# A change to a kernel

A Trainium2 kernel in raw Bass. Each change is traced through the code before it is run; then its result is given, and at the end why.

## The inputs

From the reference program:

~~~python
D_MODEL = 2048
BATCH = 1
SEQ = 256
DEPTH = 2
DEC_BATCH = 8
DEC_SEQ = 4
PAST_LEN = 2048
PAGE_SIZE = 128
N_MIXERS = 2
N_HG = (DEPTH + 1) // 2
N_GLA = DEPTH // 2
HG_KEY = 128
HG_HEADS = D_MODEL // HG_KEY
HG_VAL = D_MODEL // HG_HEADS
HG_DIM = HG_HEADS * HG_KEY
GLA_HEADS = 4
GLA_KEY_DIM = D_MODEL // 2
GLA_VAL_DIM = D_MODEL
GLA_KEY = GLA_KEY_DIM // GLA_HEADS
GLA_VAL = GLA_VAL_DIM // GLA_HEADS
GLA_RANK = 16
GLA_GATE_NORM = 16.0
GLA_IN = 2 * GLA_KEY_DIM + 2 * GLA_VAL_DIM + GLA_RANK
D_FF = 4 * D_MODEL
CHUNK = 64
ALPHA = (2.0 * DEPTH) ** 0.25
BETA = (8.0 * DEPTH) ** -0.25
EPS = 1e-5
kernel_name = "hgrn2_gla_adaln_deepnorm_step"
_drawn_inputs = setup_inputs
def setup_inputs(seed: int = 0) -> dict:
    key = jax.random.key(seed)
    ks = jax.random.split(key, 32)
    nrm = lambda k, shape, s: jax.random.normal(k, shape, jnp.float32) * s
    d_sc = D_MODEL ** -0.5
    hg_w_in = jnp.concatenate([
        nrm(ks[0], (N_HG, D_MODEL, HG_DIM), d_sc),
        nrm(ks[1], (N_HG, D_MODEL, HG_DIM), d_sc),
        nrm(ks[2], (N_HG, D_MODEL, HG_DIM), d_sc * BETA),
        nrm(ks[3], (N_HG, D_MODEL, HG_DIM), d_sc)], -1)
    gla_w_in = jnp.concatenate([
        nrm(ks[4], (N_GLA, D_MODEL, GLA_KEY_DIM), d_sc),
        nrm(ks[5], (N_GLA, D_MODEL, GLA_KEY_DIM), d_sc),
        nrm(ks[6], (N_GLA, D_MODEL, GLA_VAL_DIM), d_sc * BETA),
        nrm(ks[7], (N_GLA, D_MODEL, GLA_VAL_DIM), d_sc),
        nrm(ks[8], (N_GLA, D_MODEL, GLA_RANK), d_sc)], -1)
    return {
        "x_prompt": nrm(ks[9], (BATCH, SEQ, D_MODEL), 1.0),
        "x_sample": nrm(ks[10], (DEC_BATCH, DEC_SEQ, D_MODEL), 1.0),
        "state_hgrn": nrm(ks[11], (N_HG, DEC_BATCH, HG_HEADS, HG_KEY, HG_VAL), 0.5),
        "state_gla": nrm(ks[12], (N_GLA, DEC_BATCH, GLA_HEADS, GLA_KEY, GLA_VAL), 0.5),
        "c_prompt": nrm(ks[13], (BATCH, D_MODEL), 1.0),
        "c_sample": nrm(ks[14], (DEC_BATCH, D_MODEL), 1.0),
        "w_ada": nrm(ks[15], (DEPTH, D_MODEL, 6 * D_MODEL), d_sc * 0.5),
        "b_ada": nrm(ks[16], (DEPTH, 6 * D_MODEL), 0.02),
        "ln_w": 1.0 + nrm(ks[17], (DEPTH, 2, D_MODEL), 0.02),
        "ln_b": nrm(ks[18], (DEPTH, 2, D_MODEL), 0.02),
        "hg_w_in": hg_w_in,
        "hg_lb_raw": nrm(ks[19], (N_HG, HG_DIM), 0.5),
        "hg_norm_w": 1.0 + nrm(ks[20], (N_HG, HG_DIM), 0.02),
        "hg_w_out": nrm(ks[21], (N_HG, HG_DIM, D_MODEL), HG_DIM ** -0.5 * BETA),
        "gla_w_in": gla_w_in,
        "gla_w_gk2": nrm(ks[22], (N_GLA, GLA_RANK, GLA_KEY_DIM), GLA_RANK ** -0.5),
        "gla_b_gk": nrm(ks[23], (N_GLA, GLA_KEY_DIM), 0.1),
        "gla_norm_w": 1.0 + nrm(ks[24], (N_GLA, GLA_VAL_DIM), 0.02),
        "gla_w_out": nrm(ks[25], (N_GLA, GLA_VAL_DIM, D_MODEL), GLA_VAL_DIM ** -0.5 * BETA),
        "w_up": nrm(ks[26], (DEPTH, D_MODEL, D_FF), d_sc),
        "w_down": nrm(ks[27], (DEPTH, D_FF, D_MODEL), D_FF ** -0.5 * BETA),
    }
def setup_inputs(seed=0):
    import zlib
    import numpy as np
    out = dict(_drawn_inputs(seed))
    spreads = {}
    factors = {'hg_norm_w': 8.0, 'gla_norm_w': 8.0}
    for name, (base, spread) in spreads.items():
        noise = np.random.default_rng([zlib.crc32(name.encode()), seed]).standard_normal(out[name].shape)
        drawn = base * np.exp(spread * noise) if base else spread * noise
        out[name] = __import__('jax').numpy.asarray(drawn.astype(out[name].dtype))
    for name, factor in factors.items():
        out[name] = (out[name] * factor).astype(out[name].dtype)
    return out
~~~

## The kernel

This version passes the check below. Parts that the changes do not touch are left out, as marked.

~~~python
import numpy as np
import concourse.bass as bass
from concourse import mybir
F32 = mybir.dt.float32
F32R = mybir.dt.float32r
U8 = mybir.dt.uint8
ALU = mybir.AluOpType
ACT = mybir.ActivationFunctionType
P = 128
D = 2048
KB = D // P
TP, NB, TB = 256, 8, 4
TS = NB * TB
T = TP + TS
# ... lines 15 to 24 left out
RING = 8
# ... lines 26 to 28 left out
class Stage:
    def __init__(self, before, iters, steps, ada=None, emptied_by="", lead=0):
        self.before, self.iters, self.steps, self.lead = before, iters, steps, lead
        self.emptied_by = emptied_by
        self.emptied0 = {e: before.emptied0[e] + before.iters * before.emptied_by.count(e) if before else 0 for e in "AV"}
        self.ada = ada or {}
        self.n_ada = sum(self.ada.values())
        order = [("w", g) for g in range(min(AHEAD, steps))]
        a = 0
        for s in range(max(steps, 1)):
            for _ in range(self.ada.get(s, 0)):
# ... lines 40 to 47 left out
        self.p0 = before.p0 + before.iters * len(before.emptied_by) if before else 0
# ... lines 49 to 60 left out
    def first_ada(self, s):
        return sum(count for t, count in self.ada.items() if t < s)
    def emptied(self, n, p):
        e = self.emptied_by[p]
        return e, self.emptied0[e] + n * self.emptied_by.count(e) + self.emptied_by[:p + 1].count(e)
    def bank(self, p):
        return 2 * ((self.p0 + p) % 2)
    def bank_free(self, n, p):
        if p >= 2:
            return self.emptied(n, p - 2)
        st, p = self, p - 2
        if not isinstance(n, int) or n > 0:
            return self.emptied(n - 1, p + len(self.emptied_by))
        while p < 0:
            st = st.before
            if st is None or not st.emptied_by:
                return None
            p += len(st.emptied_by) * st.iters
        return st.emptied(p // len(st.emptied_by), p % len(st.emptied_by))
    def split_slot(self, g):
        return (self.w0 + g) % SPLIT
    def ring(self, n, kind, i):
        if kind == "lead":
            r = self.r0 + AHEAD + i
            return r % RING, r // RING + 1
        if kind == "w" and i >= self.steps:
            pos = self.per + i - self.steps
        else:
            pos = self.place[(kind, i)]
        if isinstance(n, int):
            r = self.r0 + n * self.per + pos
            if n or pos >= AHEAD:
                r += self.lead
            return r % RING, r // RING + 1
        r = self.r0 + self.lead + pos
        return r % RING, r // RING + 1 + n * (self.per // RING)
    def evicted(self, n, at):
        st, at = self, at - RING
        while at < 0:
            if isinstance(n, int) and n == 0:
                st = st.before
                if st is None:
                    return None
                n = st.iters - 1
            else:
                n = n - 1
            at += len(st.items(n))
        kind, i = st.items(n)[at]
        if kind == "w":
            return kind, st.tile(n, i)
# ... lines 111 to 117 stand in the diff
GLO = Stage(GLA, 1, 32, emptied_by="V" * 8)
MLP1 = Stage(GLO, 4, 64, emptied_by="A" * 8 + "V" * 8)
ADA_HG, ADA_HGO, ADA_LN0, ADA_MLP0, ADA_LOW = 5, 13, 15, 16, 20
OUT_ORDER = [(0, 0), (0, 1), (0, 2), (1, 0), (1, 1), (1, 2), (0, 3), (1, 3)] + [
    (p, t) for p in range(2, 8) for t in range(4)]
OUT_DONE = [6, 7] + [4 * p + 3 for p in range(2, 8)]
class Memory:
    def __init__(self, nc):
        self.nc = nc
        self.at = (nc.sbuf_base + 31) // 32 * 32
        self.top = nc.sbuf_usable_end
    def put(self, name, shape, dtype=F32, at=None):
        size = int(np.prod(shape[1:])) * (1 if dtype == U8 else 4)
        size = (size + 31) // 32 * 32
        start = self.at if at is None else at
        assert start + size <= self.top, (name, start + size - self.top)
        t = self.nc.alloc_sbuf_tensor_at(name, list(shape), dtype, offset=start)
        if at is None:
            self.at = start + size
        return t
    def scratch(self, regions, items):
        out, spots = {}, [list(r) for r in regions]
        sized = [(int(np.prod(i[1][1:])) * (1 if U8 in i else 4), i) for i in items]
        for size, (name, shape, *dtype) in sorted(sized, key=lambda si: -si[0]):
            size = (size + 31) // 32 * 32
            spot = min((s for s in spots if s[0] + size <= s[1]), key=lambda s: s[1] - s[0], default=None)
            assert spot, (name, size, [b - a for a, b in spots])
            out[name.split(".")[1]] = self.put(name.replace(".", "_"), shape, dtype[0] if dtype else F32, at=spot[0])
            spot[0] += size
        return out
def build_program(nc, A):
    mem = Memory(nc)
    raw = mem.put("raw", [P, RING, 1024])
    w_hi = mem.put("w_hi", [P, SPLIT, 4, 256], F32R)
    w_lo = mem.put("w_lo", [P, SPLIT, 4, 256], F32R)
    a_hi = mem.put("a_hi", [P, KB, T], F32R)
    a_lo = mem.put("a_lo", [P, KB, T], F32R)
    z = mem.put("z", [P, KB, T])
    mod_at = mem.at
    mod = mem.put("mod", [P, DEPTH, 6 * KB, NSEQ])
    ident = mem.put("ident", [P, P])
    ones = mem.put("ones", [P, P])
    masks = mem.put("masks", [P, 8, P], U8)
    bmask = mem.put("bmask", [P, NB])
    b_ada_at = mem.at
# ... lines 163 to 169 stand in the diff
    c1 = mem.put("c1", [P, KB, NSEQ])
    c0 = mem.put("c0", [P, KB, NSEQ])
    awb = mem.put("awb", [P, 2, KB])
    mu = mem.put("mu", [P, T])
    rstd_at = mem.at
    rstd = mem.put("rstd", [P, T])
    act0 = mem.at
    act_hi = mem.put("act_hi", [P, KB, T], F32R)
    act_lo = mem.put("act_lo", [P, KB, T], F32R)
    half, act1, end = act0 + KB * T * 4, mem.at, mem.top
    o_buf = mem.put("o_buf", [P, KB, T], at=act0)
    boot = mem.scratch([(act0, act1), (act1, end)], [
        ("boot.x", [P, 3, D]), ("boot.c", [P, D]), ("boot.rows", [P, 4, P]),
# ... lines 183 to 189 stand in the diff
    hg = mem.scratch([(half, act1), (act1, end)], common("hg") + [
        ("hg.v", [P, 2, T]), ("hg.g", [P, 2, T]), ("hg.att", [P, 2, 3, P]), ("hg.atts", [64, 2, TS]),
        ("hg.tm", [P, 2, 4, P]), ("hg.ts", [96, 4, P], F32R), ("hg.vsm", [96, 2, NB, P], F32R), ("hg.sq", [P, T]),
        ("hg.s0", [P, 2, NB, P]), ("hg.sp", [P, 2, P]), ("hg.ada", [P, 256])])
    gl = mem.scratch([(mod_at, mod_at + 6 * KB * NSEQ * 4), (c_t_at, rstd_at),
                      (b_ada_at, b_ada_at + DEPTH * 6 * KB * 4), (half, act1), (act1, end)],
                     [("gl.sp", [P, GLA_V]), ("gl.low", [P, T])] + common("gl") + [
        ("gl.v", [P, 4, T]), ("gl.g", [P, 4, T]), ("gl.att", [P, 3, P]), ("gl.atts", [64, TS]),
        ("gl.vt", [P, 2, GLA_V]), ("gl.kt", [P, 2, 2, P]), ("gl.vs", [96, GLA_V], F32R), ("gl.ks", [96, 2, P], F32R),
        ("gl.ksm", [96, 2, 2, P], F32R), ("gl.s0", [P, 4, 2, GLA_V]), ("gl.s1", [P, 2, 2, GLA_V]), ("gl.gk2", [P, 2, P]), ("gl.sel", [P, NB // 2, 2, TB])])
    gl_qz = gl["suf"][:, :, :].rearrange("p j t -> p (j t)").rearrange("p (j b q c) -> p j b q c", j=2, b=2, c=36)
    gl_qw = gl["suf"][:, :, :].rearrange("p j t -> p (j t)").rearrange("p (j b c) -> p j b c", j=2, b=2)
    gl_os = gl["v"][:, :, :].rearrange("p v t -> p (v t)")[:, 0:GLA_V]
    yout = mem.scratch([(act0, act1)], [("yout.y", [P, 3, D])])["y"]
    main = nc.alloc_psum_tensor("main", [P, 4, 512], F32)
    b4, b5, b6, b7 = (nc.alloc_psum_tensor(f"bank{i}", [P, 512], F32) for i in (4, 5, 6, 7))
    sems = {}
    def S(name):
        if name not in sems:
            sems[name] = nc.alloc_semaphore(name)
        return sems[name]
    raw_loaded = [S(f"raw_loaded{i}") for i in range(RING)]
    hi_ready = S("hi_ready")
    lo_ready = S("lo_ready")
    tile_done = S("tile_done")
    ada_used = S("ada_used")
    panel_read = {"A": S("panel_read_act"), "V": S("panel_read_dve")}
    act_step, dve_step, pool_step = S("act_step"), S("dve_step"), S("pool_step")
    ada_copied = S("ada_copied")
    ada_turned = S("ada_turned")
    mod_ready = S("mod_ready")
    boot_loaded, boot_set = S("boot_loaded"), S("boot_set")
    boot_turned, boot_read = S("boot_turned"), S("boot_read")
    c_exp, c_ready, lb_exp, lb_ready, lb_logs = S("c_exp"), S("c_ready"), S("lb_exp"), S("lb_ready"), S("lb_logs")
    a_float = S("a_float")
    a_sample = S("a_sample")
    a_high = S("a_high")
    a_ready = S("a_ready")
    act_high, act_ready = S("act_high"), S("act_ready")
    z_done = S("z_done")
    z_ready = S("z_ready")
    ln_sum, ln_mean, ln_centered = S("ln_sum"), S("ln_mean"), S("ln_centered")
    ln_parts, ln_parts_out = S("ln_parts"), S("ln_parts_out")
# ... lines 233 to 236 left out
    z_before = {HGO: 0, MLP0: 8, GLO: 8 + 8 * MLP0.iters, MLP1: 16 + 8 * MLP0.iters}
# ... lines 238 to 274 left out
    def panel(st, p, n=2):
        return main[:, st.bank(p):st.bank(p) + n, 0:T]
# ... lines 277 to 288 left out
    def mixer_stores(engine, i):
        if i == 0:
            mixer_stored(engine, H, HG_PAIRS, HG_PAIRS)
        elif i == 2:
            mixer_stored(engine, G, GLA_HEADS * NB // 2, GLA_HEADS * 2)
# ... lines 294 to 296 left out
    def _(sp):
        rows = boot["rows"]
        boots = [
# ... lines 300 to 310 left out
            (boot["x"][0:TS, 2, :], A["x_sample"].rearrange("b t d -> (b t) d")),
        ]
        assert len(boots) == BOOT_LOADS
        for dst, src in boots:
            sp.dma_start(dst, src).then_inc(boot_loaded, 16)
        def load(st, n, source):
            for at, (kind, i) in enumerate(st.items(n)):
                slot, _ = st.ring(n, kind, i)
                before = st.evicted(n, at)
# ... lines 320 to 333 left out
        def ada_tile(layer, kb, col):
            return w_ada[layer, kb * P:(kb + 1) * P, cols(col, ADA_W)]
# ... lines 336 to 339 left out
        def mlp_tile(layer):
            def source(n, kind, i):
# ... lines 342 to 345 left out
                if i < 32:
                    return weights(w_up[layer], i % 4 * 512, n * D + i // 4 * 256)
                return weights(w_down[layer], n * D + i % 4 * 512, (i // 4 - 8) * 256)
# ... lines 349 to 357 left out
        run(HG, hg_tile)
        run(HGO, out_tile(hg_out))
# ... lines 360 to 369 left out
    def _(pe):
        mm, turn = nc.tensor.matmul, nc.tensor.transpose
        def gemm(st, n, g, p, t, x_hi, x_lo, blocks=(0, 1), between=None):
# ... lines 373 to 389 left out
        def ada(st, n, i, kb, bank, col, first, kind="a"):
# ... lines 391 to 396 left out
        def ada_turn(count, places, src):
            pe.wait_ge(ada_copied, count)
            for i, place in enumerate(places):
                last = turn(place, src[:, i * P:(i + 1) * P], ident[:, :])
# ... lines 401 to 404 left out
        def turn_samples(bank, at, src, copies=3):
            for j in range(copies):
                last = mm(bank[32 * j:32 * j + 32, at:at + P], src, ident[:, :], start=True, stop=True,
                          skip_group_check=True, tile_position=(0, 32 * j))
            return last
        def sample_scores(at, lhs, rhs, start=True, stop=True):
            for j in range(2):
                mm(b6[32 * j:32 * j + 32, at:at + 32], lhs, rhs, start=start, stop=stop, skip_group_check=True,
                   tile_position=(0, 32 * j))
        def turn_group(parts):
# ... lines 415 to 417 left out
            for at, src, r in parts:
                last = turn(main[:, groups % 4, at:at + r], src, ident[0:r, 0:r])
# ... lines 420 to 425 left out
        for i in range(3):
            r = P if i < 2 else TS
# ... lines 428 to 430 left out
        for n in range(4):
            if n:
                pe.wait_ge(ada_copied, n)
            for i in range(KB):
                ada(ADA0, n, i, i, b5, 0, i == 0)
            if n:
                pe.wait_ge(mod_ready, n)
            ada_turn(n + 1, [b7[:, 0:P], b7[:, P:2 * P]], boot["ada"])
        def hg_level(n, L, prev):
# ... lines 440 to 442 left out
            if L == 0:
                pe.wait_ge(panel_read["V"], HG.emptied(n, 1)[1])
# ... lines 445 to 468 left out
        def hg_turn(pn, h):
            if h == 0:
                pe.wait_ge(H["kd_ready"], pn + 1)
                pe.wait_ge(panel_read["A"], HG.emptied(pn, 2)[1])
# ... lines 473 to 475 left out
            for j, (src, t) in enumerate([("v", 0), ("v", 1), ("k", 0), ("k", 1)]):
                src = hg["v"] if src == "v" else hg["x"][:, 1]
                last = turn(b6[:, j * P:(j + 1) * P], src[:, h, t * P:(t + 1) * P], ident[:, :])
            last.then_inc(H["turned"], 1)
        def hg_sample_turn(pn):
            pe.wait_ge(mod_ready, 5 + pn)
            for j, (src, h) in enumerate([("v", 0), ("v", 1), ("k", 0), ("k", 1)]):
                src = hg["v"] if src == "v" else hg["x"][:, 1]
                last = turn_samples(b7, j * P, src[:, h, TP:T])
# ... lines 485 to 530 left out
        def hg_step(n, s, own, prev):
# ... lines 532 to 547 left out
                    hg_sum(pn, 0)
                    hg_prompt_state(pn)
                elif s == 7:
                    hg_out_head(pn, 1)
                elif s == 8:
                    hg_sum(pn, 1)
                if 8 <= s <= 11:
                    hg_sample_state(pn, s - 8, ADA_HG + n)
            if own:
                if s in HG.ada:
                    first = HG.first_ada(s)
                    if first == 0 and prev:
                        pe.wait_ge(H["level_read"], 9 * n - 1)
                    for i in range(first, first + HG.ada[s]):
                        ada(HG, n, i, i, b5, 0, i == 0)
                if s >= 10:
                    hg_level(n, s - 10, prev)
                if s == 12:
                    if prev:
                        pe.wait_ge(H["ss_read"], 4 * n)
                    ada_turn(ADA_HG + n, [b7[:, 0:P], b7[:, P:2 * P]], hg["ada"])
        def hg_iteration(n, prev):
            for s in range(16):
                if s < 4 and isinstance(n, int):
                    pe.wait_ge(a_ready, s + 1)
                gemm(HG, n, s, s // 4, s % 4, a_hi, a_lo, between=lambda: hg_step(n, s, True, prev))
        def out_projection(st, tail, event, after=None):
            for s, (p, t) in enumerate(OUT_ORDER):
                if s < 6:
                    tail(2 * s)
                if s < 3 or s == 6:
                    pe.wait_ge(a_ready, 4 * event + t + 1)
                gemm(st, 0, s, p, t, a_hi, a_lo, between=lambda: [
                    tail(x) for x in ((2 * s + 1,) if s < 5 else (11, 12) if s == 5 else ())])
                if after:
                    after(s)
        def hgo_ada(s):
            if s in HGO.ada:
                first = HGO.first_ada(s)
                if first == 0:
                    pe.wait_ge(H["level_read"], 9 * HG_PAIRS - 1)
                for i in range(first, first + HGO.ada[s]):
                    ada(HGO, 0, i, i % KB, b5 if i < KB else b4, 0, i % KB == 0)
# ... lines 591 to 597 stand in the diff
            if filler:
                filler(0, 5)
            pe.wait_ge(ln_sum, i + 1)
            mm(b4[:, 0:T], ones[:, :], mu[:, :], start=True, stop=True).then_inc(ln_mean, 1)
            if filler:
                filler(5, RING)
            for c in range(4):
                pe.wait_ge(ln_squared, 4 * i + c + 1)
                for j in range(4):
                    last = mm(b5[32 * j:32 * j + 32, 0:T], ones[:, 0:32], ln["sq"][:, 4 * c + j, :], start=c == 0,
                              stop=c == 3, skip_group_check=True, tile_position=(0, 32 * j))
            last.then_inc(ln_parts, 1)
            pe.wait_ge(ln_parts_out, i + 1)
            mm(b4[:, 0:T], ones[:, :], rstd[:, :], start=True, stop=True).then_inc(ln_var, 1)
            if filler:
                filler(RING, KB)
        def ln0_ada(first, last):
            for i in range(first, last):
                ada(MLP0, 0, i, i, b6, 0, i == 0, kind="lead")
        def ln1_ada(first, last):
            if first == 0:
                pe.wait_ge(mod_ready, ADA_MLP0 + MLP0.iters - 1)
            for i in range(first, last):
                ada(LOW, 0, i, i, b6, 0, i == 0)
        def mlp(st, event, with_ada):
            for n in range(st.iters):
                for s in range(64):
                    if n == 0 and s < 4:
                        pe.wait_ge(a_ready, 4 * event + s + 1)
                    if 32 <= s < 36:
                        for kp in (1, 2):
                            pe.wait_ge(act_ready, act_base[event] + 8 * n + 2 * (s - 32) + kp)
# ... lines 630 to 636 stand in the diff
                            kb, c = divmod(i, 2)
                            ada(st, n, i, kb, b4, 256 * c, i == 0)
                    if with_ada and s == 52:
                        ada_turn(ADA_MLP0 + n, [b6[:, i * P:(i + 1) * P] for i in range(4)], mlp_b["ada"])
        hg_iteration(0, False)
        with pe.Fori(1, HG_PAIRS) as n:
            hg_iteration(n, True)
        out_projection(HGO, lambda s: hg_step(HG_PAIRS, s, False, True), 1, hgo_ada)
        layer_norm(0, 2, ln0_ada)
        pe.wait_ge(mod_ready, ADA_LN0 - 1)
        ada_turn(ADA_LN0, [b7[:, 0:P], b7[:, P:2 * P]], mlp_b["ada"])
        mlp(MLP0, 2, True)
        layer_norm(1, 3, ln1_ada)
        ada_turn(ADA_LOW, [b7[:, 0:P], b7[:, P:2 * P]], mlp_b["ada"])
        def gl_level(n, L, prev):
            x = gl["x"][:, L % 2]
            lhs, rhs = (gl["k"], gl["q"]) if L == 0 else (x, x)
            bank = b4 if L % 2 == 0 else b5
            if L == 0:
                pe.wait_ge(panel_read["A"], GLA.emptied(n, 1)[1])
                if prev:
                    pe.wait_ge(G["ss_read"], 8 * n)
                    pe.wait_ge(G["o_read"], 4 * n)
            else:
                pe.wait_ge(G["level_ready"], 8 * n + L)
            if L == 1 and prev:
                pe.wait_ge(G["rstd_ready"], n)
            if L >= 1:
                pe.wait_ge(G["level_read"], 9 * n + (L if L <= 2 else L - 1))
            if L <= 2:
                for j in range(2):
                    sample_scores(32 * L, lhs[:, j, TP:T], rhs[:, j, TP:T], j == 0, j == 1)
            tiles = [(slice(0, P), slice(P, TP))] if L == 8 else [(slice(t * P, (t + 1) * P),) * 2 for t in range(2)]
            for t, (rows_, cols_) in enumerate(tiles):
                for j in range(2):
                    last = mm(bank[:, t * P:(t + 1) * P], lhs[:, j, rows_], rhs[:, j, cols_], start=j == 0, stop=j == 1)
            last.then_inc(G["level_done"], 1)
        def gl_gate(n, j, prev):
            if j == 0:
                if prev:
                    pe.wait_ge(G["ps_read"], 2 * n)
                else:
                    pe.wait_ge(panel_read["A"], LOW.emptied(0, 0)[1])
# ... lines 680 to 818 left out
        mlp(MLP1, 5, False)
        layer_norm(3, None)
        for c in range(4):
            pe.wait_ge(y_ready, c + 1)
            for i in range(3):
                g = 3 * c + i
                r = P if i < 2 else TS
# ... lines 826 to 831 left out
    def _(act):
# ... lines 833 to 843 left out
        def split_h(e, first, src_sem=None, src_base=0, after_first=None):
            for c in range(4):
                if c == 1 and after_first:
                    after_first()
                if src_sem is not None:
# ... lines 849 to 870 left out
        for n in range(4):
# ... lines 872 to 874 left out
            F(boot["ada"][:, :], b5[:, 0:256], ACT.Copy).then_inc(ada_copied, 1)
        act.wait_ge(boot_turned, 15)
        for g in range(AHEAD):
            cast(HG, 0, g)
        act.wait_ge(h_terms, 1)
        split_h(0, 0)
        def silu_soft(M, x, src):
            step(F(x, src, ACT.Abs))
# ... lines 883 to 908 left out
        def head_rstd(M, wait, src, width):
            act.wait_ge(M["summed"], wait)
            step(F(rstd[:, :], src[:, 0:T], ACT.Ln, scale=1.0 / width, bias=eps[:, :]))
# ... lines 912 to 917 left out
        def hg_ada_copy(used, count, bank=b5):
# ... lines 919 to 921 left out
            F(hg["ada"][:, :], bank[:, 0:256], ACT.Copy).then_inc(ada_copied, 1)
        def hg_step(n, s, own, prev):
            pn = n - 1
            if prev:
                if s == 8 and not own:
                    hg_ada_copy(HGO.ada_tile(0, KB), ADA_HGO)
# ... lines 928 to 969 left out
            if own:
                if s == 5:
                    if prev:
                        act.wait_ge(H["s_turned"], pn + 1)
                    panel_done(HG, n, 3)
                    t1, t2 = hg["x"][:, 0], hg["x"][:, 1]
                    F(t1, panel(HG, 0), ACT.Copy).then_inc(panel_read["A"], 1)
                    act.wait_ge(panel_read["A"], HG.emptied(n, 0)[1])
# ... lines 978 to 980 left out
                    act.wait_ge(H["gate_lin"], n + 1)
                    for h in range(2):
                        last = F(hg["k"][:, h], t1[:, h], ACT.Exp, bias=lbv[:, 1, cols(2 * n + h, 1)])
                    last.then_inc(H["k_ready"], 1)
                    act.wait_ge(H["gate_mix"], n + 1)
                    step(F(hg["suf"][:, :, :], hg["suf"][:, :, :], ACT.Exp))
                    F(hg["suf"][:, :, :], hg["suf"][:, :, :], ACT.Ln, bias=ones[:, 0:1]).then_inc(H["gate_soft"], 1)
                elif s == 8:
                    hg_ada_copy(HG.ada_tile(n, KB), ADA_HG + n)
                    panel_done(HG, n, 7)
                    silu_soft(H, hg["q"][:, :, :], panel(HG, 1))
                elif s == 9:
                    silu_exp(H, 2 * n + 1, hg["q"][:, :, :])
                elif s == 12:
                    panel_done(HG, n, 11)
                    F(hg["v"][:, :, :], panel(HG, 2), ACT.Copy).then_inc(panel_read["A"], 1)
                if s >= 10:
                    level_exp(H, hg, n, s - 9)
        def hg_iteration(n, prev):
            for s in range(16):
                cast(HG, n, s + AHEAD)
                hg_step(n, s, True, prev)
            panel_done(HG, n, 15)
            if prev:
                act.wait_ge(H["o_ready"], 2 * n)
            silu_soft(H, hg["g"][:, :, :], panel(HG, 3))
        act.wait_ge(a_ready, 4)
        for h in range(2):
            hg_load(0, h)
        hg_iteration(0, False)
        tally.start("hg_act")
        with act.Fori(1, HG_PAIRS) as n:
            tally.at(n, 1)
            hg_iteration(n, True)
        tally.end(HG_PAIRS - 1)
        def out_projection(st, tail):
            act.wait_ge(tile_done, st.w0)
            for c in range(3):
                split_o(c)
            for s in range(32):
                cast(st, 0, s + AHEAD)
                for x in ((2 * s, 2 * s + 1) if s < 5 else (10, 11, 12, 13) if s == 5 else ()):
                    tail(x)
# ... lines 1024 to 1030 stand in the diff
        out_first(HGO)
        out_projection(HGO, lambda s: hg_step(HG_PAIRS, s, False, True))
        def filler_copy(used, count):
            act.wait_ge(ada_used, used)
            act.wait_ge(ada_turned, count - 1)
            F(mlp_b["ada"][:, 0:256], b6[:, 0:256], ACT.Copy).then_inc(ada_copied, 1)
        def layer_norm(i, e, after_first=None):
            mixer_stores(act, i)
            for c in range(4):
                act.wait_ge(ln_centered, 4 * i + c + 1)
                F(ln["sq"][:, 4 * c:4 * c + 4, :], z[:, 4 * c:4 * c + 4, :], ACT.Square).then_inc(ln_squared, 1)
            act.wait_ge(ln_parts, i + 1)
            F(rstd[:, :], b5[:, 0:T], ACT.Copy).then_inc(ln_parts_out, 1)
            act.wait_ge(ln_var, i + 1)
            step(F(rstd[:, :], b4[:, 0:T], ACT.Ln, scale=1.0 / (32 * D), bias=eps[:, :]))
            F(rstd[:, :], rstd[:, :], ACT.Exp, scale=-0.5).then_inc(ln_rstd, 1)
            if e is not None:
                split_h(e, i + 1, ln_scaled, 4 * i, after_first)
        def mlp(st, e, n, with_ada, last_n=False):
            for s in range(64):
                if not (last_n and s + AHEAD >= 64):
                    cast(st, n, s + AHEAD)
                if s % 4 == 0 and 4 <= s <= 32:
                    p = s // 4 - 1
                    panel_done(st, n, s - 1)
                    r = mlp_b["r"][:, p % 2]
                    if p >= 2:
                        act.wait_ge(act_ready, act_base[e] + 8 * n + p - 1)
                    F(r, panel(st, p), ACT.Relu).then_inc(panel_read["A"], 1)
                    act.wait_ge(panel_read["A"], st.emptied(n, p)[1])
                    F(act_hi[:, 2 * p:2 * p + 2, :], r, ACT.Square).then_inc(act_high, 1)
                if with_ada and s == 49:
                    act.wait_ge(ada_used, st.ada_tile(n, st.n_ada))
                    act.wait_ge(ada_turned, ADA_MLP0 - 1 + n)
                    F(mlp_b["ada"][:, :], b4[:, :], ACT.Copy).then_inc(ada_copied, 1)
        layer_norm(0, 2, lambda: filler_copy(MLP0.a0 + KB, ADA_LN0))
        with act.Fori(0, MLP0.iters) as n:
            mlp(MLP0, 2, n, True)
        layer_norm(1, 3, lambda: filler_copy(LOW.a0 + KB, ADA_LOW))
        def gl_load(n, b):
            act.dma_start(gl["s0"][:, b % 4], gl_state[cols(n, 1), b].rearrange("h k j v -> (h k) j v")
                          ).then_inc(G["s0_loaded"][b % 4], 16)
        def gl_store(n, b):
            act.wait_ge(G["ss_read"], 8 * n + b + 1)
# ... lines 1075 to 1082 left out
        def gl_step(n, s, own, prev):
            pn = n - 1
            if prev:
# ... lines 1086 to 1101 left out
                for v, at in enumerate((6, 7, 8, 9)):
                    if s == at:
# ... lines 1104 to 1112 left out
            if own:
# ... lines 1114 to 1123 left out
                if s == 5:
# ... lines 1125 to 1127 left out
                    F(gl["q"][:, :, :], panel(GLA, 0), ACT.Copy, scale=GLA_K ** -0.5).then_inc(panel_read["A"], 1)
                elif s == 8:
                    panel_done(GLA, n, 7)
                    F(gl["k"][:, :, :], panel(GLA, 1), ACT.Copy).then_inc(panel_read["A"], 1)
                elif s in (12, 16):
                    j = (s - 12) // 4
                    panel_done(GLA, n, s - 1)
                    F(gl["v"][:, 2 * j:2 * j + 2, :], panel(GLA, 2 + j), ACT.Copy).then_inc(panel_read["A"], 1)
                elif s == 20:
                    panel_done(GLA, n, 19)
                    silu_soft(G, gl["g"][:, 0:2, :], panel(GLA, 4))
# ... lines 1139 to 1160 left out
        def gl_iteration(n, prev):
# ... lines 1162 to 1165 left out
            silu_soft(G, gl["g"][:, 2:4, :], panel(GLA, 5))
# ... lines 1167 to 1175 left out
        with act.Fori(1, GLA_HEADS) as n:
            tally.at(n, 1)
            gl_iteration(n, True)
        tally.end(GLA_HEADS - 1)
# ... lines 1180 to 1182 left out
        with act.Fori(0, MLP1.iters - 1) as n:
            mlp(MLP1, 5, n, False)
        mlp(MLP1, 5, MLP1.iters - 1, False, last_n=True)
# ... lines 1186 to 1193 left out
        for c in range(4):
            for i in range(3):
                r = P if i < 2 else TS
# ... lines 1197 to 1199 left out
    def _(dve):
        tally = Tally(dve, dve_step)
        step = tally.step
        V = nc.vector
# ... lines 1204 to 1209 left out
        def low_part(e, c, src):
            dve.wait_ge(a_high, 4 * e + c + 1)
            V.tensor_tensor(a_lo[:, 4 * c:4 * c + 4, :], src, a_hi[:, 4 * c:4 * c + 4, :].bitcast(F32),
# ... lines 1213 to 1218 left out
        def mod_update(layer, block0, groups, count, src):
            dve.wait_ge(ada_turned, count)
            for i in range(groups):
                out = mod[:, layer, cols(block0 + 8 * i, 8), :].rearrange("p (j s) q -> p s j q", s=2)
                bias = b_ada[:, layer, cols(block0 + 8 * i, 8)].rearrange("p (j s) -> p s j", s=2)
                for s_ in range(2):
                    ps = src[i][:, s_ * P:(s_ + 1) * P].rearrange("p (j q) -> p j q", q=32)[:, :, 0:NSEQ]
# ... lines 1226 to 1231 left out
        for layer in range(2):
            last = V.tensor_copy(b_ada[:, layer, :], main[:, 0, 96 * layer:96 * layer + 96])
# ... lines 1234 to 1258 left out
        for i in range(3):
            r = P if i < 2 else TS
# ... lines 1261 to 1271 left out
        for g in range(AHEAD):
            split(HG, 0, g)
# ... lines 1274 to 1282 left out
        def silu_lin(M, count, x, src):
            dve.wait_ge(M["silu_soft"], count)
            V.scalar_tensor_tensor(out=x, in0=src, scalar=0.0, in1=x, op0=ALU.min, op1=ALU.subtract
                                   ).then_inc(M["silu_lin"], 1)
        def silu_mul(M, count, x, src, st, n, p):
            dve.wait_ge(M["silu_exp"], count)
            V.tensor_tensor(x, x, src, ALU.mult).then_inc(panel_read["V"], 1)
            dve.wait_ge(panel_read["V"], st.emptied(n, p)[1])
        def level_mul(M, buf, n, L):
            dve.wait_ge(M["exp_ready"], 8 * n + L)
            x = buf["x"][:, L % 2]
            for second, src in ((False, buf["k"]), (True, buf["q"])):
                xs = halves(x, L, second)
                last = V.tensor_tensor(xs, xs, halves(src, L, second), ALU.mult)
# ... lines 1297 to 1319 left out
        def sample_split(M, count, parts):
            dve.wait_ge(M["s_turned_read"], count)
            for part, src in parts:
                last = V.tensor_tensor(part, src, part.bitcast(F32), ALU.subtract)
# ... lines 1324 to 1339 left out
        def hg_step(n, s, own, prev):
            pn = n - 1
            if prev:
                if s == 0:
                    silu_mul(H, 2 * pn + 2, hg["g"][:, :, :], panel(HG, 3), HG, pn, 3)
# ... lines 1345 to 1361 left out
                for x, at in enumerate((8, 9, 10, 11)):
                    if s == at:
# ... lines 1364 to 1374 left out
                    o = o_buf[:, cols(2 * pn + h, 1), :].rearrange("p a t -> p (a t)")
                    step(V.tensor_tensor(o, o, rstd[:, :], ALU.mult))
                    V.scalar_tensor_tensor(out=o, in0=o, scalar=vec[:, cols(KB + 2 * pn + h, 1)], in1=hg["g"][:, h],
                                           op0=ALU.mult, op1=ALU.mult).then_inc(H["o_ready"], 1)
            if own:
                if s == 5:
                    t1, t2, pre, suf = hg["x"][:, 0], hg["x"][:, 1], hg["pre"], hg["suf"]
                    dve.wait_ge(H["gate_log"], n + 1)
                    step(V.scalar_tensor_tensor(out=pre[:, :, :], in0=t1, scalar=0.0, in1=t2, op0=ALU.min,
                                                op1=ALU.subtract))
                    V.tensor_tensor(t1, pre[:, :, :], t1, ALU.subtract).then_inc(H["gate_lin"], 1)
                    for h in range(2):
                        last = V.tensor_scalar(t2[:, h], pre[:, h], lbv[:, 1, cols(2 * n + h, 1)], None, ALU.add)
                    step(last)
                    for h in range(2):
                        last = V.tensor_scalar(pre[:, h], t2[:, h], lbv[:, 2, cols(2 * n + h, 1)], None, ALU.max)
                    step(last)
                    for h in range(2):
                        last = V.scalar_tensor_tensor(out=suf[:, h], in0=t2[:, h], scalar=lbv[:, 2, cols(2 * n + h, 1)],
                                                      in1=pre[:, h], op0=ALU.min, op1=ALU.subtract)
                    last.then_inc(H["gate_mix"], 1)
                elif s == 7:
                    dve.wait_ge(H["gate_soft"], n + 1)
                    step(V.tensor_tensor(hg["pre"][:, :, :], hg["pre"][:, :, :], hg["suf"][:, :, :], ALU.add))
                    V.memset(hg["suf"][:, :, :], 0.0).then_inc(H["gates_ready"], 1)
                elif s == 8:
                    silu_lin(H, 2 * n + 1, hg["q"][:, :, :], panel(HG, 1))
                elif s == 9:
                    silu_mul(H, 2 * n + 1, hg["q"][:, :, :], panel(HG, 1), HG, n, 1)
                if s >= 10:
                    level_mul(H, hg, n, s - 9)
                    hg_read(n, s - 10, prev)
                if s == 13:
                    mod_update(0, 8 * n + 2 * KB, 1, ADA_HG + n, [b7])
        def hg_iteration(n, prev):
            for s in range(16):
                split(HG, n, s + AHEAD)
                hg_step(n, s, True, prev)
            silu_lin(H, 2 * n + 2, hg["g"][:, :, :], panel(HG, 3))
        hg_iteration(0, False)
        tally.start("hg_dve")
        with dve.Fori(1, HG_PAIRS) as n:
            tally.at(n, 1)
# ... lines 1418 to 1424 stand in the diff
                                       in1=z[:, kb, 0:TP], op0=ALU.mult, op1=ALU.add)
            k = slice(gate * KB + 2 * j, gate * KB + 2 * j + 2)
            V.tensor_tensor(seqs(zs[:, :, :]), seqs(src[:, :, TP:T]), per_token(mod[:, layer, k, 1:NSEQ]), ALU.mult
                            ).then_inc(panel_read["V"], 1)
            dve.wait_ge(panel_read["V"], st.emptied(n, p)[1])
            zk = z[:, 2 * j:2 * j + 2, TP:T]
            V.tensor_tensor(zk, zk, zs[:, :, :], ALU.add).then_inc(z_done, 1)
            dve.wait_ge(z_done, z_before[st] + 8 * n + j + 1)
        def out_projection(st, tail, e, layer):
            for c in range(3):
                low_part(e, c, o_buf[:, 4 * c:4 * c + 4, :])
            for s in range(32):
                split(st, 0, s + AHEAD)
                for x in ((2 * s, 2 * s + 1) if s < 5 else (10, 11, 12, 13) if s == 5 else ()):
                    tail(x)
                if s == 5:
                    low_part(e, 3, o_buf[:, 12:16, :])
                if s and s - 1 in OUT_DONE:
# ... lines 1443 to 1454 stand in the diff
        out_projection(HGO, lambda s: hg_step(HG_PAIRS, s, False, True), 1, 0)
        def layer_norm(i, e):
            layer, which = divmod(i, 2)
            w, b = lnv[:, 0, layer, which, :], lnv[:, 1, layer, which, :]
            if e is not None:
                nl, shift = (i + 1) // 2, 3 * ((i + 1) % 2)
                sc = mod[:, nl, (shift + 1) * KB:(shift + 2) * KB, :]
                sh = mod[:, nl, shift * KB:(shift + 1) * KB, :]
                step(V.tensor_tensor(c1[:, :, :], sc, per_seq(w), ALU.mult))
                step(V.tensor_tensor(c0[:, :, :], sc, per_seq(b), ALU.mult))
                step(V.tensor_tensor(c0[:, :, :], c0[:, :, :], sh, ALU.add))
                V.tensor_scalar(awb[:, 0, :], w, ALPHA, None, ALU.mult)
                step(V.tensor_scalar(awb[:, 1, :], b, ALPHA, None, ALU.mult))
            dve.wait_ge(ln_mean, i + 1)
            step(V.tensor_scalar(mu[:, :], b4[:, 0:T], 1.0 / D, None, ALU.mult))
            for c in range(4):
                zc = z[:, 4 * c:4 * c + 4, :]
                V.tensor_tensor(zc, zc, mu[:, :].unsqueeze(1).to_broadcast([P, 4, T]), ALU.subtract
                                ).then_inc(ln_centered, 1)
            dve.wait_ge(ln_rstd, i + 1)
            def scale(c):
                zc = z[:, 4 * c:4 * c + 4, :]
                V.tensor_tensor(zc, zc, rstd[:, :].unsqueeze(1).to_broadcast([P, 4, T]), ALU.mult
                                ).then_inc(ln_scaled, 1)
            if e is None:
                for c in range(4):
                    scale(c)
                return
            for c in range(4):
                scale(c)
                if c >= 2:
                    dve.wait_ge(a_ready, 4 * e + c - 1)
                dve.wait_ge(ln_scaled, 4 * i + c + 1)
                sample_h(c)
                if c:
                    low_part(e, c - 1, ln["h"][:, (c - 1) % 2])
            low_part(e, 3, ln["h"][:, 1])
        def mlp(st, e, n, layer, with_ada, last_n=False):
            for s in range(64):
                if not (last_n and s + AHEAD >= 64):
                    split(st, n, s + AHEAD)
                if s % 4 == 0 and 4 <= s <= 32:
                    p = s // 4 - 1
                    r = mlp_b["r"][:, p % 2]
# ... lines 1499 to 1502 left out
                if s % 4 == 0 and s > 32:
                    if s == 36:
                        dve.wait_ge(z_ready, 1 if st is MLP0 else 3)
                    dve.wait_ge(tile_done, st.tile(n, s - 1) + 1)
                    residual(st, n, s // 4 - 1, layer, 5, s // 4 - 9)
# ... lines 1508 to 1510 left out
            residual(st, n, 15, layer, 5, 7)
# ... lines 1512 to 1514 left out
        with dve.Fori(0, MLP0.iters) as n:
            tally.at(n, 0)
            mlp(MLP0, 2, n, 0, True)
        tally.end(MLP0.iters)
# ... lines 1519 to 1552 left out
        def gl_step(n, s, own, prev):
            pn = n - 1
            if prev:
                if s == 0:
                    silu_mul(G, 2 * pn + 2, gl["g"][:, 2:4, :], panel(GLA, 5), GLA, pn, 5)
# ... lines 1558 to 1570 left out
            if own:
# ... lines 1572 to 1585 left out
                elif s == 20:
                    silu_lin(G, 2 * n + 1, gl["g"][:, 0:2, :], panel(GLA, 4))
                elif s == 21:
                    silu_mul(G, 2 * n + 1, gl["g"][:, 0:2, :], panel(GLA, 4), GLA, n, 4)
# ... lines 1590 to 1603 left out
        def gl_iteration(n, prev):
# ... lines 1605 to 1607 left out
            silu_lin(G, 2 * n + 2, gl["g"][:, 2:4, :], panel(GLA, 5))
# ... lines 1609 to 1620 left out
        with dve.Fori(1, GLA_HEADS) as n:
            tally.at(n, 1)
            gl_iteration(n, True)
        tally.end(GLA_HEADS - 1)
# ... lines 1625 to 1627 left out
        with dve.Fori(0, MLP1.iters - 1) as n:
            tally.at(n, 0)
            mlp(MLP1, 5, n, 1, False)
        tally.end(MLP1.iters - 1)
        mlp(MLP1, 5, MLP1.iters - 1, 1, False, last_n=True)
        layer_norm(3, None)
        for g in range(12):
            c, i = divmod(g, 3)
            r = P if i < 2 else TS
# ... lines 1637 to 1639 left out
    def _(pool):
# ... lines 1641 to 1678 left out
        feature_sum(0, z_before[HGO])
# ... lines 1680 to 1692 left out
class Tally:
# ... lines 1694 to 1700 left out
        self.name, self.before = name, self.count
    def at(self, n, first):
        self.turn = n * STEPS[self.name] - first * STEPS[self.name]
    def end(self, iterations):
# ... lines 1705 to 1712 left out
def shape_constants():
# ... lines 1714 to 1719 left out
    bmask = (np.arange(P)[:, None] % TS // TB == np.arange(NB)[None, :]).astype(np.float32)
# ... lines 1721 to 1735 left out
~~~

## The check

Each version is built for the chip and then run in the instruction-level simulator with its race detector on. The run must end, and the outputs must be finite and agree with the reference within bounds. A version can fail by a data race, a semaphore race, a deadlock, NaN or inf, wrong values, a read of memory that it has not written, or a refusal by the build. The simulator fills memory that was never written with NaN and refuses most reads of bytes that still belong to an earlier tile.

## Change 1, to the kernel above

~~~diff
--- before.py
+++ after.py
@@ -111,7 +111,7 @@
         return kind, st.a0 + i if kind == "lead" else st.ada_tile(n, i)
 ADA0 = Stage(None, 4, 0, {0: KB})
 HG = Stage(ADA0, HG_PAIRS, 16, {3: 3, 4: 3, 5: 3, 6: 3, 7: 4}, "AVAV")
-HGO = Stage(HG, 1, 32, {1: 4, 2: 6, 3: 6, 5: 8, 11: 4, 17: 4}, emptied_by="V" * 8)
+HGO = Stage(HG, 1, 32, {1: 4, 2: 4, 3: 4, 4: 4, 9: 4, 14: 4, 19: 4, 24: 4}, emptied_by="V" * 8)
 MLP0 = Stage(HGO, 4, 64, {s: 4 for s in range(0, 48, 6)}, "A" * 8 + "V" * 8, lead=KB)
 LOW = Stage(MLP0, 1, 4, {0: KB}, emptied_by="A")
 GLA = Stage(LOW, GLA_HEADS, 24, emptied_by="AAAAVV")
@@ -163,7 +163,9 @@
     b_ada = mem.put("b_ada_t", [P, DEPTH, 6 * KB])
     lnv = mem.put("lnv", [P, 2, DEPTH, 2, KB])
     vec = mem.put("vec", [P, 56])
+    lbv_at = mem.at
     lbv = mem.put("lbv", [P, 4, KB])
+    zs = mem.put("zs", [P, 2, TS], at=lbv_at)
     eps = mem.put("eps", [P, 1])
     c_t_at = mem.at
     c_t = mem.put("c_t", [P, KB, 32])
@@ -183,7 +185,7 @@
         ("boot.masks", [P, 8, P]), ("boot.c_f", [P, KB, NSEQ]),
         ("boot.c_e", [P, KB, NSEQ]), ("boot.ada", [P, 256])])
     ln = mem.scratch([(act0, act1)], [("ln.sq", [P, KB, T]), ("ln.h", [P, 2, 4, T])])
-    mlp_b = mem.scratch([(act1, end)], [("mlp.r", [P, 2, 2, T]), ("mlp.ada", [P, 512]), ("mlp.zs", [P, 2, TS])])
+    mlp_b = mem.scratch([(act1, end)], [("mlp.r", [P, 2, 2, T]), ("mlp.ada", [P, 512])])
     common = lambda m: [(f"{m}.x", [P, 2, 2, T]), (f"{m}.q", [P, 2, T]), (f"{m}.k", [P, 2, T]),
                         (f"{m}.pre", [P, 2, T]), (f"{m}.suf", [P, 2, T]), (f"{m}.qd", [P, 2, TS]),
                         (f"{m}.dec", [P, 2, NB])]
@@ -591,7 +593,7 @@
             if s == 7:
                 pe.wait_ge(H["ss_read"], 4 * HG_PAIRS)
                 ada_turn(ADA_HGO, [b7[:, 0:P], b7[:, P:2 * P]], hg["ada"])
-            elif s == 21:
+            elif s == 28:
                 pe.wait_ge(mod_ready, ADA_HGO)
                 ada_turn(ADA_HGO + 1, [b7[:, 0:P], b7[:, P:2 * P]], hg["ada"])
         def layer_norm(i, event, filler=None):
@@ -630,7 +632,7 @@
                     up = s < 32
                     gemm(st, n, s, s // 4, s % 4, *((a_hi, a_lo) if up else (act_hi, act_lo)))
                     if with_ada and s in st.ada:
-                        if s == 0:
+                        if s == 0 and n > 0:
                             pe.wait_ge(mod_ready, ADA_MLP0 - 1 + n)
                         first = st.first_ada(s)
                         for i in range(first, first + st.ada[s]):
@@ -1024,7 +1026,7 @@
                 if s == 5:
                     (act.wait_ge(H["o_ready"], 16) if st is HGO else act.wait_ge(G["o_ready"], GLA_HEADS))
                     split_o(3)
-                if s == 19 and st is HGO:
+                if s == 26 and st is HGO:
                     hg_ada_copy(HGO.ada_tile(0, 2 * KB), ADA_HGO + 1, b4)
         def out_first(st):
             act.wait_ge(*((H["o_ready"], 14) if st is HGO else (G["o_ready"], GLA_HEADS - 1)))
@@ -1418,7 +1420,7 @@
             hg_iteration(n, True)
         tally.end(HG_PAIRS - 1)
         def residual(st, n, p, layer, gate, j):
-            src, zs = panel(st, p), mlp_b["zs"]
+            src = panel(st, p)
             for i in range(2):
                 kb = 2 * j + i
                 V.scalar_tensor_tensor(out=z[:, kb, 0:TP], in0=src[:, i, 0:TP], scalar=mod[:, layer, gate * KB + kb, 0:1],
@@ -1443,12 +1445,11 @@
                     p = OUT_DONE.index(s - 1)
                     dve.wait_ge(tile_done, st.tile(0, s - 1) + 1)
                     if p == 0:
-                        mixer_stores(dve, 2 * layer)
                         if layer:
                             dve.wait_ge(z_ready, 2)
                     residual(st, 0, p, layer, 2, p)
-                if st is HGO and s in (10, 23):
-                    i = (10, 23).index(s)
+                if st is HGO and s in (10, 30):
+                    i = (10, 30).index(s)
                     mod_update(1, 8 * i, 1, ADA_HGO + i, [b7])
             dve.wait_ge(tile_done, st.tile(0, 31) + 1)
             residual(st, 0, 7, layer, 2, 7)
~~~

### Trace

1. The hunks in order.
   - `HGO` ada map: 32 tiles move from steps {1,2,3,5,11,17} to {1,2,3,4,9,14,19,24}, four each. It touches ring order, b5 (i<16), b4 (i≥16) and `ada_used`.
   - `lbv_at`, and `zs` [P,2,TS] placed over `lbv`.
   - `mlp_b` loses `mlp.zs`.
   - PE: the second HGO turn moves from s=21 to s=28 (b7, `mod_ready`, `ada_turned`).
   - PE `mlp`: the `mod_ready` wait at s=0 is kept only for n>0.
   - ACT: the copy of b4 moves from s=19 to s=26.
   - `residual`: `src` only; `zs` is now the outer tensor.
   - DVE: `mixer_stores(dve, 2 * layer)` is removed; `mod_update` moves from s=23 to s=30.

2. Map size. New sum: 8 × 4 = 32, old: 4+6+6+8+4+4 = 32. `n_ada` and the stage's length of 64 items are unchanged, so later stages keep their ring positions. `first_ada` gives 0,4,8,12 at s=1..4 and 16,20,24,28 at s=9,14,19,24. The bank choice `b5 if i < KB else b4` splits exactly at s=4/s=9.

3. When does the sixteenth tile of b5 get issued on PE? Each trip of `out_projection` with s < 5 runs `tail(2 * s)`, then `gemm` with `between` calling `tail(2 * s + 1)`, then `after(s)`. Old: i=10..15 issued in `after(3)`, before `tail(8)`. New: i=12..15 issued in `after(4)`, behind `tail(8)` and `tail(9)`. The new map therefore crosses two tail steps.

4. Who consumes that group? ACT at s=4 runs tails 8 and 9. In tail 8, `if s == 8 and not own: hg_ada_copy(HGO.ada_tile(0, KB), ADA_HGO)` is first among the printed actions. It copies b5 to `hg["ada"]` and makes `ada_copied` 13. By its name and arguments the copy waits for `ada_used` to cover 16 HGO tiles; its wait lines are left out, but reading b5 needs that. So `ada_copied` cannot reach 13 before PE's `after(4)`.

5. Does PE need `ada_copied` 13 in tails 8 or 9? PE `hg_step` has `if 8 <= s <= 11: hg_sample_state(pn, s - 8, ADA_HG + n)`. In the tail n = `HG_PAIRS` = 8, so the count passed is 5 + 8 = 13, equal to `ADA_HGO`. The body of `hg_sample_state` is left out, so which counter uses 13 is tested by elimination.
   - `ada_copied`: ADA0 gives 4, HG trip n gives 5+n, HGO's first copy gives 13. In an own trip the copy is at ACT s==8 after tiles at s=3..7, so a PE wait for 5+n at s==8 closes.
   - `ada_turned`: own turn 5+n is issued at PE s==12, behind s==8..11 on the same queue. A wait there would hang the unchanged HG loop.
   - `mod_ready`: count 5+n follows from that turn, at DVE s==13. The same hang.
   So 13 can only be an `ada_copied` count. Its purpose fits: the sample state would need b5 after the ada group has left it.

6. Run the waits by hand. Old: PE after(3) finishes tile 16; ACT copies in tail 8; `ada_copied` = 13; PE's `tail(8)` passes. New: at PE s=4, `tail(8)` calls `hg_sample_state(7, 0, 13)` with only 12 tiles of the group issued. ACT's copy waits for 16. The last four stand in PE's own stream behind this wait, in `after(4)`. PE waits for ACT, ACT waits for PE. If the wait sat only on x=1 it would be in `tail(9)`, still before `after(4)`; only a wait confined to x=2 or 3 (tails 10 and 11, at s=5) would escape. Without any wait, a call entering b5 in the middle of an ada group would be a different fault. The cycle follows from the printed order, with the exact wait line unprinted.

7. Second HGO group. i=16..31 go to b4 at s=9..24, the hg tails ending at s=5. ACT copies at s=26, PE turns at s=28 after `mod_ready` 13, and DVE updates at s=30. First turn: PE s=7, DVE s=10. Each consumer follows its producer in step number, so no cycle here.

8. Does `zs` fit over `lbv`? `lbv` is 4·16·4 = 256 bytes, `zs` 2·32·4 = 256 bytes, and sizes are multiples of 32, so `eps` is untouched. The printed readers of `lbv` are HG s==6 on ACT and s==5 on DVE, last at n=7. The first `zs` write is HGO s=7 on DVE. DVE waited for `gate_soft` 8 at HG s=7, raised by ACT after both Exps using `lbv`; the Trainium skill's PSUM page calls the ScalarE and VectorE queues strict FIFO. That closes the ACT read. Within `residual`, `zs` is written before it is read, with the `panel_read["V"]` wait between. Both operands of the final add start at partition 0, a legal VectorE form.

9. Removed `mixer_stores(dve, ...)`: what can DVE now overwrite while a store reads? `zs` has left the scratch at act1. `z`, `a_lo`, `c1`, `c0` and `awb` need a look. For HG none lies in `(half, act1)` or `(act1, end)`. For GLA, best fit puts `gl.s0` (16384) in the 18432-byte half, `gl.s1` (8192) in the last region, `gl.vt` (4096) over `c_t`..`mu`, and `gl.sp` (2048) in the half's remaining 2048. So `c1` and `c0` overlay a PE operand, not a state buffer being stored. DVE writes touching `ln` scratch come after `ln_rstd`, which ACT raises only after `mixer_stores(act, i)`. This closes for printed accesses.

10. MLP0 n=0 without `mod_ready` 15: the ada tiles write b4 after `gemm` s=0, itself behind `a_ready` 9, hence behind `ln_rstd` and ACT's read of b4. The turn at 15 used b7, not b4; the turn at s=52 uses b6, whose reader is the filler copy already awaited by `ada_turn(ADA_LN0)`. Nothing opens.

11. Weighing: the overlay, the removed store wait and the MLP0 wait all close. The first HGO group finishing in `after(4)` instead of `after(3)` places it behind PE's own `tail(8)`, which carries count 13. That cycle does not depend on timing and is met first. Doubt remains only because the body of `hg_sample_state` is left out. The forecast is a deadlock between PE and ACT at HGO step 4.

Verdict before the run: it deadlocks (chance of passing: 17 in 100).

### Result

The version passed the check. It also gave the right result on a Trainium2 chip.

## Why change 1 passed

A near version failed with a data race:

~~~text
RaceCondition: Single-core race (core 0)
WRITE(gl_x_106) without proper synchronization with prior op READ(awb_68) which is Pool instruction #190, but this WRITE is only synchronized with Pool instructions through #189.
Prior Instruction I-28269 :  PL TensorScalarPtr wait:S[a_sample]>=9 out=[dt.float32@z_54_set:[[4608, 128], [1, 288]]] in=[dt.float32@z_54_set:[[4608, 128], [1, 288]], dt.float32@awb_68_set:[[32, 128], [1, 1]], dt.float32@awb_68_set+16:[[32, 128], [1, 1]]] op0=AluOpType.mult reverse0=False op1=AluOpType.add reverse1=False apply_transpose=False is_tensor_scalar_addr=False is_scalar_tensor_tensor=False is_tensor_tensor_scan=False negate_second_output=False 
[cut]
~~~

From that version to this one:

~~~diff
--- before.py
+++ after.py
@@ -164,5 +164,7 @@
     lnv = mem.put("lnv", [P, 2, DEPTH, 2, KB])
     vec = mem.put("vec", [P, 56])
+    lbv_at = mem.at
     lbv = mem.put("lbv", [P, 4, KB])
+    zs = mem.put("zs", [P, 2, TS], at=lbv_at)
     eps = mem.put("eps", [P, 1])
     c_t_at = mem.at
@@ -171,5 +173,4 @@
     c0 = mem.put("c0", [P, KB, NSEQ])
     awb = mem.put("awb", [P, 2, KB])
-    zs = mem.put("zs", [P, 2, TS])
     mu = mem.put("mu", [P, T])
     rstd_at = mem.at
~~~

The riskiest edit is the new home of `zs`. In the near version it stood between `awb` and `mu`, inside the span `(c_t_at, rstd_at)` that `gl` scratch reuses. With nine sequences that span is 2048 + 576 + 576 + 128 + 1152 = 4480 bytes, and `zs` made it 4736. `gl.x` is 4 · 288 · 4 = 4608 bytes and comes first of the 4608-byte items, so the best-fit `min(...)` in `scratch` dropped it there, over `awb`. The message shows it: `WRITE(gl_x_106)` against Pool's `READ(awb_68)`, ordered only through Pool instruction #189, not #190.

`zs = mem.put("zs", [P, 2, TS], at=lbv_at)` leaves the span at 4480, so `gl.x` cannot fit. The overlay is sound: both tensors take 256 bytes. ACT's last printed `lbv` read precedes its `gate_soft` increment, and DVE waits for `gate_soft` before reaching `residual`. Leaving `mlp_b` also removes DVE's `zs` writes from the bytes that mixer stores read, so the removed `mixer_stores(dve, 2 * layer)` guarded nothing printed. The rule comes from the code (`scratch`) and the message: overlaid bytes need the last reader ordered before the new writer.

The trace in hindsight. Step 6 is wrong. It turned `hg_sample_state(pn, s - 8, ADA_HG + n)` into a wait for `ada_copied` 13 in `tail(8)` or `tail(9)`. Step 5 got there by elimination over a passed argument, never showing at which of the four calls it is awaited. Step 6 noted the escape itself: a wait confined to the later calls falls in tails 10 and 11, after `after(4)` has issued tiles 12 to 15. The printed lines prove no cycle, and the pass excludes one; which call waits is not shown. Step 11 repeats the error when it calls the cycle independent of timing and rests the forecast on it.

Step 8 compared the two sizes but never asked what the placement does to the `gl` spans. Step 9 packed `gl.s0`, `gl.s1`, `gl.vt` and `gl.sp` but not `gl.x`. Adding up the span, 4480 bytes against 4608, would have shown the narrow margin. It placed `gl.vt` over `c_t`..`mu` but drew its conclusion only for `c1` and `c0`; those 4096 bytes also cover `awb` and part of `mu`. Steps 2, 7 and 10 hold on the printed lines.

To carry over. When a small buffer moves in a layout whose address spans feed a best-fit scratch allocator, sum each span in bytes and see which item newly fits, then check the last readers under it. Do not infer a wait from a count passed to an unprinted helper.
